# A change to a kernel

A Trainium2 kernel in Tile. Each change is traced through the code before it is run; then its result is given, and at the end why.

## The inputs

From the reference program:

~~~python
D_MODEL = 1024
BATCH = 1
SEQ = 512
DEPTH = 2
HEAD_DIM = 64
ROT_DIM = HEAD_DIM // 4
ROPE_THETA = 500000.0
BLOCK_Q = 128
NORM_EPS = 1e-6
D_FF = 2816
DIL_PAIRS = ((128, 1), (512, 4), (2048, 16))
A_GROUPS = len(DIL_PAIRS)
A_SLOTS = 6
B_HEADS = 8
B_KV = 2
B_REP = B_HEADS // B_KV
CMP_BLOCK = 32
CMP_STRIDE = 16
CMP_HIDDEN = 2 * HEAD_DIM
SEL_BLOCK = 64
N_SELECT = 16
WINDOW = 512
FORCE_SCORE = 1e4
C_HEADS = 6
A_WIDTH = A_SLOTS * HEAD_DIM
B_WIDTH = B_HEADS * HEAD_DIM
C_WIDTH = C_HEADS * HEAD_DIM
MIX_WIDTH = A_WIDTH + B_WIDTH + C_WIDTH
A_IN = 3 * A_GROUPS * A_WIDTH
B_Q_IN = B_WIDTH
B_KV_IN = 3 * 2 * B_KV * HEAD_DIM
B_GATE_IN = 3 * B_HEADS
B_IN = B_Q_IN + B_KV_IN + B_GATE_IN
C_IN = 3 * C_WIDTH
IN_WIDTH = A_IN + B_IN + C_IN
kernel_name = 'hybrid_dilated_nsa_stickbreak_macaron'
_drawn_inputs = setup_inputs
def setup_inputs(seed: int = 0) -> dict:
    key = jax.random.key(seed)
    ks = jax.random.split(key, 24)
    def nrm(k, shape, fan_in):
        return jax.random.normal(k, shape, jnp.float32) * (fan_in ** -0.5)
    def gain(k, shape):
        return 1.0 + 0.01 * jax.random.normal(k, shape, jnp.float32)
    L = DEPTH
    x = jax.random.normal(ks[0], (BATCH, SEQ, D_MODEL), jnp.float32)
    offset = jax.random.randint(ks[1], (BATCH, 1), 0, 1024)
    positions = (offset + jnp.arange(SEQ, dtype=jnp.int32)[None, :]).astype(jnp.int32)
    return {
        'x': x,
        'positions': positions,
        'norm_ffn1': gain(ks[2], (L, D_MODEL)),
        'ffn1_w1': nrm(ks[3], (L, D_MODEL, D_FF), D_MODEL),
        'ffn1_w3': nrm(ks[4], (L, D_MODEL, D_FF), D_MODEL),
        'ffn1_w2': nrm(ks[5], (L, D_FF, D_MODEL), D_FF),
        'norm_mix': gain(ks[6], (L, D_MODEL)),
        'w_in': nrm(ks[7], (L, D_MODEL, IN_WIDTH), D_MODEL),
        'cmp_pe_k': 0.1 * jax.random.normal(ks[8], (L, CMP_BLOCK, HEAD_DIM), jnp.float32),
        'cmp_w1_k': nrm(ks[9], (L, CMP_BLOCK * HEAD_DIM, CMP_HIDDEN), CMP_BLOCK * HEAD_DIM),
        'cmp_w2_k': nrm(ks[10], (L, CMP_HIDDEN, HEAD_DIM), CMP_HIDDEN),
        'cmp_pe_v': 0.1 * jax.random.normal(ks[11], (L, CMP_BLOCK, HEAD_DIM), jnp.float32),
        'cmp_w1_v': nrm(ks[12], (L, CMP_BLOCK * HEAD_DIM, CMP_HIDDEN), CMP_BLOCK * HEAD_DIM),
        'cmp_w2_v': nrm(ks[13], (L, CMP_HIDDEN, HEAD_DIM), CMP_HIDDEN),
        'w_gate': nrm(ks[14], (L, D_MODEL, 3 * D_MODEL), D_MODEL),
        'w_up': nrm(ks[15], (L, MIX_WIDTH, D_MODEL), B_WIDTH),
        'w_out': nrm(ks[16], (L, D_MODEL, D_MODEL), D_MODEL),
        'norm_ffn2': gain(ks[17], (L, D_MODEL)),
        'ffn2_w1': nrm(ks[18], (L, D_MODEL, D_FF), D_MODEL),
        'ffn2_w3': nrm(ks[19], (L, D_MODEL, D_FF), D_MODEL),
        'ffn2_w2': nrm(ks[20], (L, D_FF, D_MODEL), D_FF),
        'norm_final': gain(ks[21], (D_MODEL,)),
    }
def setup_inputs(seed=0):
    import zlib
    import numpy as np
    out = dict(_drawn_inputs(seed))
    spreads = {}
    factors = {'norm_ffn1': 8.0,
     'norm_mix': 8.0,
     'cmp_pe_k': 8.0,
     'cmp_pe_v': 14.064,
     'norm_ffn2': 8.0,
     'norm_final': 30.101}
    for name, (base, spread) in spreads.items():
        noise = np.random.default_rng([zlib.crc32(name.encode()), seed]).standard_normal(out[name].shape)
        drawn = base * np.exp(spread * noise) if base else spread * noise
        out[name] = jnp.asarray(drawn.astype(out[name].dtype))
    for name, factor in factors.items():
        out[name] = (out[name] * factor).astype(out[name].dtype)
    return out
~~~

## The kernel

This version passes the check below. Parts that the changes do not touch are left out, as marked.

~~~python
from collections import deque
from contextlib import ExitStack
import concourse.bass as bass
import concourse.tile as tile
from concourse import mybir
from concourse._compat import with_exitstack
F32 = mybir.dt.float32
F32R = mybir.dt.float32r
I32 = mybir.dt.int32
AF = mybir.ActivationFunctionType
ALU = mybir.AluOpType
AX = mybir.AxisListType
S = 512
D = 1024
KD = D // 128
DFF = 2816
HALVES = ((0, 12), (12, 10))
A_IN = 3456
B_IN0 = A_IN
C_IN0 = A_IN + 512 + 768 + 24
EPS = 1e-6
NEG = -1.0e30
INV_FREQ = (1.0, 0.1939227432012558, 0.03760603070259094, 0.007292664609849453, 0.0014142135623842478,
            0.00027424818836152554, 5.3182957344688475e-05, 1.0313385246263351e-05)
MAGIC = 12582912.0
CHUNK = 1024
# ... lines 27 to 29 left out
    for _ in range(parts - 1):
# ... lines 31 to 41 left out
    def __init__(self, make, need=None, gap=0.0, tiles=0, pt=False):
        self.make, self.need, self.gap, self.tiles, self.pt = make, need, gap, tiles, pt
        self.t_fin = self.p_fin = not pt
        self.due, self.kind = 0.0, ""
class Trunk:
    def __init__(self, ctx, tc, ins, out):
        self.ctx, self.tc, self.nc, self.ins, self.out = ctx, tc, tc.nc, ins, out
        self.done, self.obs = set(), {}
        self.clock = 0.0
        PS = bass.MemoryType.PSUM
        pool = lambda name, **kw: ctx.enter_context(tc.tile_pool(name=name, **kw))
# ... lines 53 to 57 left out
        self.dp = pool("dp", bufs=2, space=bass.MemoryType.DRAM)
# ... lines 59 to 62 left out
    def mm(self, out, lhsT, rhs, start, stop, **kw):
        n = 1
        for d in rhs.shape[1:]:
            n *= d
        if rhs.dtype == F32R and n >= 256:
            self.clock += n / 2.4
        else:
            self.clock += max(200.0, 4 * n / 2.4)
        self.nc.tensor.matmul(out, lhsT, rhs, start=start, stop=stop, **kw)
    def acc(self):
        return self.acc_p.tile([128, 512], F32, tag="acc", name="acc")
    def sps(self):
        return self.s_p.tile([128, 512], F32, tag="s", name="sps")
    def tps(self):
        return self.t_p.tile([128, 512], F32, tag="t", name="tps")
    def ops(self):
        return self.o_p.tile([128, 512], F32, tag="o", name="ops")
    def ctile(self, shape, dt, name):
        return self.cst.tile(shape, dt, name=name, tag=name)
    def transpose(self, out, in_):
        n = in_.shape[0]
        self.clock += 107.0
        self.nc.tensor.transpose(out, in_, self.ident[:n, :n])
    def constants(self):
        nc = self.nc
        self.ident = self.ctile([128, 128], F32, "ident")
        self.ones = self.ctile([128, 2], F32, "ones")
        self.eps = self.ctile([128, 1], F32, "eps")
        nc.vector.memset(self.ident, 1.0)
        nc.vector.memset(self.ones, 1.0)
        nc.vector.memset(self.eps, EPS)
        nc.gpsimd.affine_select(self.ident, self.ident, pattern=[[-1, 128]], compare_op=ALU.is_equal,
                                fill=0.0, base=0, channel_multiplier=1)
    def load_x(self):
        nc, ins = self.nc, self.ins
        with self.tc.tile_pool(name="xp", bufs=4) as xp:
            xt = []
            for j in range(4):
                t = xp.tile([128, D], F32, tag="x", name="x")
                nc.sync.dma_start(t, ins["x"][0, j * 128:(j + 1) * 128, :])
                xt.append(t)
            gr = xp.tile([128, 128], F32, tag="gr", name="gr", bufs=1)
# ... lines 105 to 114 left out
            for k in range(KD):
# ... lines 116 to 118 left out
                t = self.hp.tile([128, 512], F32, tag="h", name="h")
# ... lines 120 to 123 left out
    def mix_constants(self):
        nc = self.nc
        ct = self.ctile
        with self.tc.tile_pool(name="cw", bufs=1) as cw:
            def W(name, shape=(128, 64)):
                return cw.tile(list(shape), F32, tag=name, name=name)
            pi = cw.tile([128, 8], I32, tag="pi", name="pi")
# ... lines 131 to 143 left out
            TWO_PI = 2.0 * math.pi
            PARTS = _split(TWO_PI, 8, 1 + 1)
            PARTS = [PARTS[0]] + _split(PARTS[1], 12, 2)
            def rnd(dst, src, mul):
                nc.vector.tensor_scalar(dst, src, mul, MAGIC, op0=ALU.mult, op1=ALU.add)
                nc.vector.tensor_scalar(dst, dst, -MAGIC, None, op0=ALU.add)
            def fma(dst, a, c, b):
                nc.vector.scalar_tensor_tensor(dst, a, c, b, op0=ALU.mult, op1=ALU.add)
            k = W("k")
            def reduce(x):
                rnd(k, x, 1.0 / TWO_PI)
                for p in PARTS:
                    fma(x, k, -p, x)
# ... lines 157 to 175 left out
            PIF = 3.1415925
# ... lines 177 to 187 left out
            self.Mbig = ct([128, 512], F32, "Mbig")
            nc.gpsimd.memset(self.Mbig, 0.0)
            nc.gpsimd.affine_select(self.Mbig[:, 384:512], self.Mbig[:, 384:512], pattern=[[-1, 128]],
                                    compare_op=ALU.is_ge, fill=NEG, base=0, channel_multiplier=1)
            self.M0 = ct([128, 256], F32, "M0")
            nc.gpsimd.memset(self.M0, 0.0)
            nc.gpsimd.affine_select(self.M0[:, 0:128], self.M0[:, 0:128], pattern=[[1, 128]],
                                    compare_op=ALU.is_ge, fill=NEG, base=0, channel_multiplier=-1)
            nc.gpsimd.affine_select(self.M0[:, 128:256], self.M0[:, 128:256], pattern=[[-1, 128]],
                                    compare_op=ALU.is_ge, fill=NEG, base=0, channel_multiplier=1)
            self.cmask = ct([128, 4], F32, "cmask")
# ... lines 199 to 205 left out
            self.M12 = ct([128, 256], F32, "M12")
            nc.gpsimd.tensor_copy(self.M12[:, 0:128], self.Mbig[:, 384:512])
            nc.vector.tensor_scalar(self.M12[:, 128:256], ps[:, :128], 1.0, -NEG, op0=ALU.subtract, op1=ALU.mult)
            nc.vector.tensor_tensor(self.M12[:, 128:256], self.M12[:, 128:256], self.Mbig[:, 384:512], op=ALU.add)
            self.selT = ct([128, 4, 128], F32, "selT")
            self.sel = ct([128, 4, 128], F32, "sel")
            nc.gpsimd.memset(self.selT, 1.0)
            nc.gpsimd.memset(self.sel, 1.0)
            nc.gpsimd.affine_select(self.selT, self.selT, pattern=[[-32, 4], [-1, 32], [0, 4]],
                                    compare_op=ALU.is_equal, fill=0.0, base=0, channel_multiplier=1)
            nc.gpsimd.affine_select(self.sel, self.sel, pattern=[[128, 4], [-4, 128]],
                                    compare_op=ALU.is_ge, fill=0.0, base=0, channel_multiplier=1)
            nc.gpsimd.affine_select(self.sel, self.sel, pattern=[[-128, 4], [4, 128]],
                                    compare_op=ALU.is_ge, fill=0.0, base=3, channel_multiplier=-1)
            self.MC = ct([128, 4, 32], F32, "MC")
            self.MC1 = ct([128, 4, 32], F32, "MC1")
            for t, v, fill in ((self.MC, 0.0, NEG), (self.MC1, 1.0, 0.0)):
                nc.gpsimd.memset(t, v)
                nc.gpsimd.affine_select(t, t, pattern=[[128, 4], [-16, 32]], compare_op=ALU.is_ge,
                                        fill=fill, base=-31, channel_multiplier=1)
    def stat_add(self, k, h):
        nc = self.nc
        if k == 0:
            self.ss = self.rp.tile([128, 512], F32, tag="ss", name="ss", bufs=1)
            nc.gpsimd.tensor_tensor(self.ss, h, h, op=ALU.mult)
        else:
            t = self.rp.tile([128, 512], F32, tag="hr", name="sq", bufs=2)
            nc.gpsimd.tensor_tensor(t, h, h, op=ALU.mult)
            nc.gpsimd.tensor_tensor(self.ss, self.ss, t, op=ALU.add)
    def rstd(self):
        nc = self.nc
# ... lines 237 to 242 left out
        tile_ = lambda n: self.rp.tile([128, 8], F32, tag=n, name=n, bufs=2)
        ms, r, t, rq = tile_("ms"), tile_("r"), tile_("rt"), tile_("rq")
        nc.vector.tensor_scalar(ms, ps[:, 0:8], 1.0 / D, EPS, op0=ALU.mult, op1=ALU.add)
        nc.scalar.activation(r, ms, AF.Ln)
        nc.scalar.activation(r, r, AF.Exp, scale=-0.5)
        nc.vector.tensor_tensor(t, ms, r, op=ALU.mult)
        nc.vector.tensor_tensor(t, t, r, op=ALU.mult)
        nc.vector.tensor_scalar(t, t, -0.5, 1.5, op0=ALU.mult, op1=ALU.add)
# ... lines 251 to 253 left out
    def rbcast(self):
        nc = self.nc
        ps = self.tps()
        for j in range(4):
            self.mm(ps[:, j * 128:(j + 1) * 128], self.r[:, j:j + 1].to_broadcast([128, 128]),
                             self.ident, start=True, stop=True)
        self.Rb = self.rp.tile([128, 512], F32, tag="Rb", name="Rb", bufs=1)
        nc.scalar.activation(self.Rb, ps, AF.Copy)
    def norm(self, gi):
        nc = self.nc
        self.gh, self.gl = [], []
        for k in range(KD):
            g = self.G[:, gi * 8 + k:gi * 8 + k + 1]
            hi = self.gp.tile([128, 512], F32R, tag="gh", name="gh")
            lo = self.gp.tile([128, 512], F32R, tag="gl", name="gl")
            nc.scalar.activation(hi, self.h[k], AF.Copy, scale=g)
            nc.vector.scalar_tensor_tensor(lo, self.h[k], g, hi.bitcast(F32), op0=ALU.mult, op1=ALU.subtract)
            self.gh.append(hi)
            self.gl.append(lo)
    def wsplit(self, srcs, nk, n):
        nc = self.nc
        m = nk * n
        raw = self.wp.tile([128, CHUNK], F32, tag="raw", name="raw", bufs=3)
        v = raw[:, :m].rearrange("p (k c) -> p k c", k=nk)
        for c0, cn, src in srcs:
            nc.sync.dma_start(v[:, :, c0:c0 + cn], src.rearrange("(k p) c -> p k c", p=128))
        hi = self.wp.tile([128, CHUNK], F32R, tag="whi", name="whi", bufs=2)
        lo = self.wp.tile([128, CHUNK], F32R, tag="wlo", name="wlo", bufs=2)
        nc.scalar.activation(hi[:, :m], raw[:, :m], AF.Copy)
        nc.vector.tensor_tensor(lo[:, :m], raw[:, :m], hi[:, :m].bitcast(F32), op=ALU.subtract)
        return (hi[:, :m].rearrange("p (k c) -> p k c", k=nk), lo[:, :m].rearrange("p (k c) -> p k c", k=nk))
    def start_stream(self, *queues):
        self.queues = [[iter(q), None] for q in queues]
        self.job = self.cur = self.run = None
        self.fetch()
# ... lines 289 to 303 left out
    def step(self):
        if self.run is None:
            if self.cur is None:
                self.fetch()
                if self.cur is None:
                    return False
            use, w = self.cur
            self.fetch()
            self.run = use(*w)
        if next(self.run, 1):
            self.run = None
        return True
    def until(self, cond):
        while not cond():
            if not self.step():
                raise RuntimeError("the stream of weights is stuck")
    def weave(self, units):
        pend, act = deque(units), []
        launch = self.clock
        def may(i):
            u = act[i]
            older = [o for o in act[:i] if o.pt]
            if u.kind == "t":
                return all(o.t_fin for o in older) and sum(not o.p_fin for o in older) < 2
            return u.kind != "p" or all(o.p_fin for o in older)
        def resume(u):
            r = next(u.gen, None)
            if r is None:
                act.remove(u)
            else:
                u.kind, u.due = r[0], self.clock + r[1]
        while pend or act:
# ... lines 336 to 353 left out
            self.clock = max(self.clock, min(times))
    def proj(self, W, r0, kcuts, c0, xs, post, pre=None, ready=None, after=()):
        ps, nk = [], sum(kcuts)
        def entries():
            k0 = 0
            for ci, kn in enumerate(kcuts):
                def use(hi, lo, k0=k0, kn=kn, ci=ci):
                    if k0 == 0:
                        if pre:
                            pre()
                        ps.extend((self.acc(), self.acc()))
                    xh, xl = xs()
                    for j, p in enumerate(ps):
                        cs = slice(j * 128, (j + 1) * 128)
                        for k in range(kn):
                            g = k0 + k
                            self.mm(p, hi[:, k, cs], xh[g], start=(g == 0), stop=False)
                            self.mm(p, hi[:, k, cs], xl[g], start=False, stop=False)
                            self.mm(p, lo[:, k, cs], xh[g], start=False, stop=(g == nk - 1))
                            if k < kn - 1 or j == 0:
                                yield 0
                    if ci < len(after):
                        after[ci]()
                    if k0 + kn == nk:
                        post(ps)
                    yield 1
                yield [(0, 256, W[r0 + k0 * 128:r0 + (k0 + kn) * 128, c0:c0 + 256])], kn, 256, use
                k0 += kn
        return ready, entries()
    def ffn(self, l, w1, w3, w2, gi):
        nc = self.nc
        w1, w3, w2 = (self.ins[n][l] for n in (w1, w3, w2))
        G = lambda: (self.gh, self.gl)
        st = {}
        def begin():
            self.norm(gi)
            st["cm"] = self.tc.tile_pool(name=f"ffn{gi}", bufs=1)
            st["fp"] = st["cm"].__enter__()
        for half, (f0, nf) in enumerate(HALVES):
            hh, hl = [], []
            for fq in range(nf // 2):
                c0 = (f0 + 2 * fq) * 128
                v = []
                def post1(ps, v=v):
                    for p in ps:
                        fp = st["fp"]
                        a = fp.tile([128, 512], F32, tag="a", name="a", bufs=2)
                        t = fp.tile([128, 512], F32, tag="t", name="t", bufs=2)
                        vv = fp.tile([128, 512], F32, tag="v", name="v", bufs=2)
                        nc.vector.tensor_tensor(a, p, self.Rb, op=ALU.mult)
                        nc.scalar.activation(t, a, AF.Tanh, scale=0.5)
                        nc.vector.scalar_tensor_tensor(vv, t, 1.0, a, op0=ALU.add, op1=ALU.mult)
                        nc.gpsimd.tensor_tensor(vv, vv, self.Rb, op=ALU.mult)
                        v.append(vv)
                def post3(ps, v=v, hh=hh, hl=hl):
                    for p, vv in zip(ps, v):
                        fp = st["fp"]
                        w = fp.tile([128, 512], F32, tag="w", name="w", bufs=2)
                        hi = fp.tile([128, 512], F32R, tag="hh", name="hh", bufs=12)
                        lo = fp.tile([128, 512], F32R, tag="hl", name="hl", bufs=12)
                        nc.vector.tensor_tensor(w, p, vv, op=ALU.mult)
                        nc.scalar.activation(hi, w, AF.Copy)
                        nc.vector.tensor_tensor(lo, w, hi.bitcast(F32), op=ALU.subtract)
                        hh.append(hi)
                        hl.append(lo)
# ... lines 419 to 424 left out
                def post2(ps, mq=mq, half=half):
                    for j, p in enumerate(ps):
                        m = 2 * mq + j
                        nc.vector.scalar_tensor_tensor(self.h[m], p, 0.25, self.h[m], op0=ALU.mult, op1=ALU.add)
                        if half == 1:
                            self.stat_add(m, self.h[m])
                    if half == 1 and mq == 3:
                        st["cm"].__exit__(None, None, None)
                        self.done.add(("ffn", gi))
                yield self.proj(w2, f0 * 128, cuts, mq * 256, lambda hh=hh, hl=hl: (hh, hl), post2)
    def project_in(self, l, cols, kn, dil, evac, pre=None, post=None, ready=None, after=()):
        W = self.ins["w_in"][l]
# ... lines 437 to 486 left out
    def st(self, dt, name):
        return self.mp.tile([128, 512], dt, tag="st", name=name, bufs=12)
    def trans4(self, view):
        ps = self.tps()
        for j in range(4):
            self.transpose(ps[:, j * 128:(j + 1) * 128], view(j))
        return ps
    def q_stacks(self, view):
        nc = self.nc
        ps = self.trans4(view)
        out = []
        for h in range(2):
            t = self.st(F32R, "qs")
            own = slice(64 * h, 64 * h + 64)
            oth = slice(64 - 64 * h, 128 - 64 * h)
            nc.scalar.activation(t[own], ps[own], AF.Copy)
            nc.vector.tensor_tensor(t[oth], ps[own], t[own].bitcast(F32), op=ALU.subtract)
            out.append(t)
        return out
    def k_dup(self, view):
        nc = self.nc
        ps = self.trans4(view)
        hi, lo = self.st(F32R, "kh"), self.st(F32R, "kl")
        nc.scalar.activation(hi, ps, AF.Copy)
        nc.vector.tensor_tensor(lo, ps, hi.bitcast(F32), op=ALU.subtract)
        return hi, lo
    def scores(self, ps, q, k, i, n):
        self.mm(ps, q[:, i * 128:(i + 1) * 128], k[0][:, :n], start=True, stop=False)
        self.mm(ps, q[:, i * 128:(i + 1) * 128], k[1][:, :n], start=False, stop=True)
    def v_split(self, V2, j, ps, heads, r):
        nc = self.nc
        src = ps.rearrange("p (h d) -> p h d", d=64)
        hi, lo = V2[:, j, :heads, 0:64], V2[:, j, :heads, 64:128]
        nc.scalar.activation(hi, src, AF.Copy, scale=r)
        nc.vector.scalar_tensor_tensor(lo, src, r, hi.bitcast(F32), op0=ALU.mult, op1=ALU.subtract)
    def attend(self, U, u, q, k, chain, V2, h, O, new, first, last, end):
# ... lines 523 to 543 left out
        for b in range(0, len(blocks), 2):
            T = self.tps()
# ... lines 546 to 553 left out
            else:
                c0 = 0
                ph = self.mp.tile([128, 512], F32R, tag="ph", name="ph", bufs=1)
                pl = self.mp.tile([128, 512], F32R, tag="pl", name="pl", bufs=1)
# ... lines 558 to 577 left out
    def head_out(self, O, h, of):
        nc = self.nc
        t = self.et("ot")[0:64]
        nc.scalar.activation(t, O[64:128, :], AF.Copy)
        nc.vector.tensor_tensor(of[64 * h:64 * h + 64, :], O[0:64, :], t, op=ALU.add)
    def o_split(self, src):
        nc = self.nc
        hi = self.mp.tile([128, 512], F32R, tag="oh", name="oh", bufs=5)
        lo = self.mp.tile([128, 512], F32R, tag="ol", name="ol", bufs=5)
        nc.scalar.activation(hi, src, AF.Copy)
        nc.vector.tensor_tensor(lo, src, hi.bitcast(F32), op=ALU.subtract)
        return hi, lo
    def c_inputs(self, l, p):
        nc = self.nc
        c = self.cin[p] = {}
        def pre():
            if p == 0:
                self.begin_mix(l)
            c["nq"] = self.mp.tile([128, 4, 128], F32, tag="oh", name="cq", bufs=5)
            c["nk"] = self.mp.tile([128, 4, 256], F32, tag="nat", name="ck", bufs=2)
            c["v"] = self.mp.tile([128, 4, 2, 128], F32R, tag="v2", name="v2", bufs=3)
        def evac(j, ps):
            r, rq = self.r[:, j:j + 1], self.rq[:, j:j + 1]
            nc.scalar.activation(c["nq"][:, j, :], ps[:, 0:128], AF.Copy, scale=rq)
            nc.scalar.activation(
                c["nk"][:, j, :].rearrange("p (h r d) -> p h r d", h=2, r=2),
                ps[:, 128:256].rearrange("p (h d) -> p h d", h=2)[:, :, None, :].to_broadcast([128, 2, 2, 64]),
                AF.Copy, scale=r)
            self.v_split(c["v"], j, ps[:, 256:384], 2, r)
        return self.project_in(l, [(C_IN0 + t * 384 + p * 128, 128) for t in range(3)], 2, False, evac, pre,
                               lambda: self.done.add(("c", l, p)),
                               after=(lambda: None, self.rstd, lambda: None, self.rbcast) if p == 0 else ())
    def c_prep(self, l, p):
        def make(U):
            c = self.cin[p]
            c["k"] = []
            yield "", 1500
            for h in range(2):
                c["k"].append(self.k_dup(lambda j: c["nk"][:, j, 128 * h:128 * h + 128]))
                yield "", 2000
                if h == 0:
                    c["q"] = self.q_stacks(lambda j: c["nq"][:, j, :])
                    yield "", 2000
            self.done.add(("cp", l, p))
        return Unit(make, need=lambda: ("c", l, p) in self.done)
    def c_unit(self, l, p, h, u):
        nc = self.nc
        def chain(i, S_, e):
            n = 128 * (i + 1)
            f = self.et("f")[:, :n]
            for t, sgn, fill in ((f, -1.0, 1.0), (e, 1.0, 0.0)):
                nc.scalar.activation(t, S_, AF.Sigmoid, scale=sgn)
                nc.gpsimd.affine_select(t[:, i * 128:], t[:, i * 128:], pattern=[[-1, 128]], compare_op=ALU.is_gt,
                                        fill=fill, base=0, channel_multiplier=1)
            nc.vector.tensor_tensor_scan(f[:, ::-1], f[:, ::-1], f[:, ::-1], 1.0, op0=ALU.mult, op1=ALU.min)
            nc.gpsimd.tensor_tensor(e[:, 0:n - 1], e[:, 0:n - 1], f[:, 1:n], op=ALU.mult)
        chain.delay = (4500, 6000)
        def make(U):
            c = self.cin[p]
            def first(O):
                if u == 0:
                    O["t"] = self.ops()
                    O["new"] = True
            def end(O):
                if u == 1:
                    if h == 0:
                        c["of"] = self.mp.tile([128, 512], F32, tag="of", name="of", bufs=1)
                    self.head_out(O["t"], h, c["of"])
                    O["free"] = self.clock + 2500
                    if h == 1:
                        self.oc.append(self.o_split(c["of"]))
                        self.done.add(("co", l, p))
                        if p == 2:
                            self.done.add(("cdone", l))
            yield from self.attend(U, u, c["q"][h], c["k"][h], chain, c["v"], h, self.O, u == 0, first, True, end)
        return Unit(make, need=lambda: ("cp", l, p) in self.done, gap=4500 if u else 3000, tiles=4 if u else 3,
                    pt=True)
    def et(self, name):
        return self.mp.tile([128, 512], F32, tag="e", name=name, bufs=6 + 1)
    def gate(self, l, mx, mq, out, ready=None):
        nc = self.nc
        def post(ps):
            for j, p in enumerate(ps):
                t = out(j)
                nc.vector.tensor_tensor(t, p, self.Rb, op=ALU.mult)
                nc.scalar.activation(t, t, AF.Tanh, scale=0.5)
        return self.proj(self.ins["w_gate"][l], 0, (4, 4), mx * D + mq * 256, lambda: (self.gh, self.gl), post,
                         ready=ready)
    def up(self, l, r0, mq, o, post, ready=None):
        n = o["n"]
        return self.proj(self.ins["w_up"][l], r0, (n,), mq * 256,
                         lambda: ([a for a, _ in o["t"]], [b for _, b in o["t"]]), post, ready=ready)
    def gates_first(self, l):
        def out(j, mq):
            y = self.hp.tile([128, 512], F32, tag="h", name="y")
            self.y.append(y)
            return y
        for mq in range(4):
            yield self.gate(l, 2, mq, lambda j, mq=mq: out(j, mq),
                            lambda mq=mq: (("mixing", l) if mq < 1 else ("co", l, 1) if mq < 2 else ("cmp", l)) in self.done)
    def up_first(self, l, o, ready):
        nc = self.nc
        for mq in range(4):
            def post(ps, mq=mq):
                for j in range(2):
                    y = self.y[2 * mq + j]
                    nc.vector.scalar_tensor_tensor(y, y, 1.0, ps[j], op0=ALU.add, op1=ALU.mult)
            yield self.up(l, 896, mq, o, post, ready)
    def merge(self, l, mx, r0, o, ready):
        nc = self.nc
        for mq in range(4):
            ts = []
            def out(j, ts=ts):
                t = self.mp.tile([128, 512], F32, tag="gt", name="gt", bufs=2)
                ts.append(t)
                return t
            def post(ps, mq=mq, ts=ts):
                for j in range(2):
                    y = self.y[2 * mq + j]
                    nc.vector.scalar_tensor_tensor(ts[j], ts[j], 1.0, ps[j], op0=ALU.add, op1=ALU.mult)
                    nc.gpsimd.tensor_tensor(y, y, ts[j], op=ALU.add)
                if mq == 3:
                    self.done.add(("merge", l, mx))
            yield self.gate(l, mx, mq, out, lambda mq=mq: ready(mq))
            yield self.up(l, r0, mq, o, post)
    def project_out(self, l):
        nc = self.nc
        yh, yl, h = [], [], []
        def pre():
            for k in range(KD):
                hi = self.gp.tile([128, 512], F32R, tag="gh", name="yh")
                lo = self.gp.tile([128, 512], F32R, tag="gl", name="yl")
                nc.scalar.activation(hi, self.y[k], AF.Copy)
                nc.vector.tensor_tensor(lo, self.y[k], hi.bitcast(F32), op=ALU.subtract)
                yh.append(hi)
                yl.append(lo)
        for mq in range(4):
            def post(ps, mq=mq):
                for j in range(2):
                    m = 2 * mq + j
                    t = self.rp.tile([128, 512], F32, tag="hr", name="hr", bufs=2)
                    nc.sync.dma_start(t, self.spill[:, m, :])
                    hn = self.hp.tile([128, 512], F32, tag="h", name="h")
                    nc.vector.scalar_tensor_tensor(hn, ps[j], 0.5, t, op0=ALU.mult, op1=ALU.add)
                    h.append(hn)
                    self.stat_add(m, hn)
                if mq == 3:
                    self.h = h
                    self.done.add(("out", l))
            yield self.proj(self.ins["w_out"][l], 0, (4, 4), mq * 256, lambda: (yh, yl), post,
                            pre=pre if mq == 0 else None,
                            ready=lambda: ("merge", l, 0) in self.done and ("merge", l, 1) in self.done)
    def b_inputs(self, l):
        nc = self.nc
        b = self.b
        def pre_q():
            b["q"] = [self.mp.tile([128, 4, 128], F32, tag="nq", name="natq", bufs=4) for _ in range(4)]
        def evac_q(j, ps):
            for p in range(4):
                nc.scalar.activation(b["q"][p][:, j, :], ps[:, p * 128:(p + 1) * 128], AF.Copy,
                                     scale=self.rq[:, j:j + 1])
        yield self.project_in(l, [(B_IN0, 512)], 2, False, evac_q, pre_q)
        b["v"], b["k"], b["nk"] = [], [None, None], []
        for br in range(2):
            def pre(br=br):
                if br == 0:
                    b["v"] = [self.mp.tile([128, 4, 2, 128], F32R, tag="v2", name="vb", bufs=3) for _ in range(2)]
                    b["natc"] = self.mp.tile([128, 4, 256], F32, tag="nat", name="natc", bufs=2)
                    b["gl"] = self.mp.tile([128, 4, 24], F32, tag="gl", name="glog", bufs=1)
                b["nk"].append(self.mp.tile([128, 4, 2, 2, 64], F32, tag="nat", name="natk", bufs=2))
            def evac(j, ps, br=br):
                r = self.r[:, j:j + 1]
                if br == 0:
                    nc.scalar.activation(b["natc"][:, j, :], ps[:, 0:256], AF.Copy, scale=r)
                    ps = ps[:, 256:512]
                else:
                    nc.vector.tensor_scalar(b["gl"][:, j, :], ps[:, 256:280], r, None, op0=ALU.mult)
                nc.scalar.activation(b["nk"][br][:, j], ps[:, 0:128].rearrange("p (g d) -> p g d", g=2)[:, :, None, :]
                                     .to_broadcast([128, 2, 2, 64]), AF.Copy, scale=r)
                self.v_split(b["v"][br], j, ps[:, 128:256], 2, r)
            def post(br=br):
                if br == 1:
                    glf = b["gl"].rearrange("p t n -> p (t n)")
                    nc.scalar.activation(glf, glf, AF.Tanh, scale=0.5)
                    nc.vector.tensor_scalar(glf, glf, 0.5, 0.5, op0=ALU.mult, op1=ALU.add)
                    b["g"] = b["gl"].rearrange("p t (h b) -> p t h b", b=3)
                self.done.add(("b", l, br))
            need = (("bk", l, 0),) if br else (("cp", l, 2), ("co", l, 1))
            ready = lambda need=need: all(f in self.done for f in need)
            yield self.project_in(l, [((B_IN0 + 512, 512), (B_IN0 + 1024, 280))[br]], 2, False, evac, pre, post, ready)
    def b_keys(self, l, br):
        def make(U):
            b = self.b
            nk = b["nk"][br]
            self.rope(nk.rearrange("p t g r d -> p t (g r) d"), False, 4)
            yield "", 4500
            b["k"][br] = []
            for g in range(2):
                b["k"][br].append(self.k_dup(lambda j: nk[:, j, g].rearrange("p r d -> p (r d)")))
                if br == 0 and g == 1:
                    self.done.add(("bk", l, 0))
                yield "", 2000
            self.done.add(("bk", l, br))
        return Unit(make, need=lambda: ("b", l, br) in self.done, tiles=2)
    def b_stacks(self, l, p):
        def make(U):
            yield "", 0
            self.b["qs"][p] = self.q_stacks(lambda j: self.b["q"][p][:, j, :])
            yield "", 2000
            self.done.add(("qs", l, p))
        return Unit(make, need=lambda: ("cq", l, p // 2) in self.done)
    def b_compress(self, l):
        nc, ins = self.nc, self.ins
        def make(U):
            b, mp = self.b, self.mp
            hid = []
            for kv in range(2):
                ps = self.trans4(lambda j: b["natc"][:, j, kv * 128:(kv + 1) * 128])
                F = [self.et("cf")[:, 0:496].rearrange("p (t g c) -> p t g c", t=8, g=2) for _ in range(2)]
# ... lines 797 to 808 left out
                for q in range(4):
                    w = mp.tile([128, 4, 128], F32, tag=("oh", "ol")[q % 2], name="cw1", bufs=5)
                    nc.sync.dma_start(w, w1[q * 512:(q + 1) * 512, :].rearrange("(t p) d -> p t d", p=128))
                    ws.append(w)
                yield "", 5000
# ... lines 814 to 817 left out
                y = mp.tile([128, 62], F32, tag="cy", name="cy", bufs=1)
                u = mp.tile([128, 62], F32, tag="cu", name="cu", bufs=1)
# ... lines 820 to 824 left out
                hd = mp.tile([128, 2, 31], F32, tag=f"hid{kv}", name="hid", bufs=1)
# ... lines 826 to 828 left out
            w2 = mp.tile([128, 3, 64], F32, tag="cw2", name="cw2", bufs=1)
# ... lines 830 to 839 left out
            kc = mp.tile([128, 2, 2, 32], F32, tag="kc", name="kc", bufs=1)
# ... lines 841 to 845 left out
            vc = mp.tile([128, 2, 128], F32R, tag="vc", name="vc", bufs=1)
# ... lines 847 to 857 left out
    def b_cmp_probs(self, l, g):
        nc = self.nc
        def make(U):
# ... lines 861 to 878 left out
            small = lambda n: mp.tile([128, 4, 4], F32, tag=n, name=n, bufs=2)
# ... lines 880 to 894 left out
            ph = mp.tile([128, 512], F32R, tag="pch", name="pch", bufs=1)
            pl = mp.tile([128, 512], F32R, tag="pcl", name="pcl", bufs=1)
# ... lines 897 to 899 left out
        def need():
            d = self.done
            return ("cmp", l) in d and ("bk", l, 1) in d and (g == 0 or ("cqfree", l) in d)
        return Unit(make, need=need, tiles=3)
    def b_unit(self, l, h, br, u):
        nc = self.nc
        pair, hh, g = h // 2, h % 2, h // 4
        def chain(i, S_, e):
            n = 128 * (i + 1)
            sm = self.mp.tile([128, 4], F32, tag="sm", name="sm", bufs=6)
            nc.vector.tensor_tensor_reduce(e, S_, self.Mbig[:, 512 - n:], op0=ALU.add, op1=ALU.min, scale=-1.0,
                                           scalar=3.0e38, accum_out=sm[:, 0:1])
            nc.scalar.activation(e, e, AF.Exp, bias=sm[:, 0:1], scale=-1.0, accum_out=sm[:, 1:2])
            nc.vector.reciprocal(sm[:, 2:3], sm[:, 1:2])
            nc.gpsimd.tensor_scalar(e, e, sm[:, 2:3], self.b["g"][:, i, h, br + 1:br + 2], op0=ALU.mult, op1=ALU.mult)
        chain.delay = (4500, 4500 * 1.3)
        def make(U):
            b = self.b
            def first(O):
                if br == 0 and u == 0:
                    O["t"] = self.ops()
                O["new"] = False
                if br == 0:
                    rows = slice(32 * (h % 4), 32 * (h % 4) + 32)
                    o, vc = O["t"][:, u * 256:(u + 1) * 256], b["vc"][rows, g, :]
                    for n, x in enumerate(b["pc"][g]):
                        self.mm(o, vc, x[rows, u * 256:(u + 1) * 256], start=(u == 0 and n == 0), stop=False,
                                skip_group_check=True)
            def end(O):
                if h == 3 and br == 0 and u == 1:
                    self.done.add(("cqfree", l))
                if br == 1 and u == 1:
                    if hh == 0:
                        b["of"] = self.mp.tile([128, 512], F32, tag="of", name="of", bufs=1)
                    self.head_out(O["t"], hh, b["of"])
                    O["free"] = self.clock + 2500
                    if hh == 1:
                        self.ob.append(self.o_split(b["of"]))
                        if h == 7:
                            self.done.add(("bdone", l))
# ... lines 940 to 943 left out
    def a_inputs(self, l, p):
        nc = self.nc
        a = self.ain[p] = {"nat": [None] * 3, "v": [None] * 3, "qk": [None] * 3}
        for g in (1, 2, 0):
            dil = g > 0
            def pre(g=g):
                a["nat"][g] = self.mp.tile([128, 4, 256], F32, tag="nat", name="nata", bufs=2)
                if g < 2:
                    a["vd"] = self.mp.tile([128, 2, 4, 128], F32, tag="v2", name="va", bufs=3)
                a["v"][g] = a["vd"][:, 1 if g == 2 else 0]
            def evac(j, ps, g=g, dil=dil):
                r = self.r[:, 4 * dil + j:4 * dil + j + 1]
                nc.scalar.activation(a["nat"][g][:, j, :], ps[:, 0:256], AF.Copy, scale=r)
                nc.vector.tensor_scalar(a["v"][g][:, j, :], ps[:, 256:384], r, None, op0=ALU.mult)
            def post(g=g, dil=dil):
                self.rope(a["nat"][g].rearrange("p t (h d) -> p t h d", d=64), dil, 4)
                self.done.add(("a", l, p, g))
# ... lines 961 to 996 left out
    def a_unit(self, l, p):
        nc = self.nc
        def make(U):
            mp = self.mp
            qk, vs = self.ain[p]["qk"], self.ain[p]["v"]
            sm = mp.tile([128, 32], F32, tag="asm", name="asm", bufs=1)
# ... lines 1003 to 1005 left out
            for h in range(2):
                rows = slice(64 * h, 64 * h + 64)
                for grp in (1, 0):
                    for ip in range(2):
                        ps = self.sps()
                        e = mp.tile([128, 512], F32, tag="nq", name="ea", bufs=4) if h else self.et("ea")
# ... lines 1012 to 1041 left out
            sn = mp.tile([128, 4, 4], F32, tag="asn", name="asn", bufs=1)
# ... lines 1043 to 1045 left out
            d = mp.tile([128, 4, 4, 2], F32, tag="ad", name="ad", bufs=1)
            nc.vector.tensor_tensor(d[:, 2], n0, n12, op=ALU.min)
            nc.vector.tensor_tensor(d[:, 0], d[:, 2], n0, op=ALU.subtract)
            nc.vector.tensor_tensor(d[:, 1], d[:, 2], n12, op=ALU.subtract)
            nc.scalar.activation(d[:, 0:2], d[:, 0:2], AF.Exp)
            nc.vector.tensor_tensor(d[:, 2], d[:, 0], l0, op=ALU.mult)
            nc.vector.tensor_tensor(d[:, 3], d[:, 1], l12, op=ALU.mult)
            nc.vector.tensor_tensor(d[:, 2], d[:, 2], d[:, 3], op=ALU.add)
            nc.vector.reciprocal(d[:, 2], d[:, 2])
            nc.vector.tensor_tensor(d[:, 0], d[:, 0], d[:, 2], op=ALU.mult)
            nc.vector.tensor_tensor(d[:, 1], d[:, 1], d[:, 2], op=ALU.mult)
            y = mp.tile([128, 4, 4, 2], F32, tag="ay", name="ay", bufs=1)
            nc.vector.tensor_tensor(y, d[:, 1, :, None, :].to_broadcast([128, 4, 4, 2]),
                                    self.cmask[:, None, :, None].to_broadcast([128, 4, 4, 2]), op=ALU.mult)
            w12 = mp.tile([128, 4, 2], F32, tag="aw", name="aw", bufs=1)
            def scale(e, cs, w):
                nc.gpsimd.tensor_scalar(e[:, cs], e[:, cs], w, 1.0, op0=ALU.mult, op1=ALU.mult)
            def weigh(grp, h, ip):
                for iq in range(2):
                    i = 2 * ip + iq
                    cs = slice(iq * 256 + (128 if grp == 0 and i == 0 else 0), iq * 256 + 256)
                    scale(es[grp, h, ip], cs, w12[:, i, h:h + 1] if grp else d[:, 0, i, h:h + 1])
            for h in range(2):
                for ip in range(2):
# ... lines 1070 to 1079 left out
            O = self.ops()
# ... lines 1081 to 1083 left out
            def pv(h, grp, ip, lo, pa):
                rows = slice(64 * h, 64 * h + 64)
                for c in range(lo, 512, 128):
                    iq, b = divmod(c // 128, 2)
                    i = 2 * ip + iq
                    if grp == 0:
                        self.mm(Ov[rows, i], vs[0][:, i - 1 + b, rows], pa[:, c:c + 128],
                                start=(ip == 0 and c == lo), stop=False, skip_group_check=True)
                    else:
                        self.mm(O[rows, i * 128:(i + 1) * 128], vs[1 + b][:, i, rows], pa[:, c:c + 128],
                                start=False, stop=(ip == 1 and c == 384), skip_group_check=True)
            for n, (h, grp, ip) in enumerate(todo):
                T = self.tps()
# ... lines 1097 to 1099 left out
                pa = mp.tile([128, 512], F32, tag=("ph", "pl")[n % 2], name="pa", bufs=1)
# ... lines 1101 to 1114 left out
    def o_split_dil(self, O, p):
        nc = self.nc
        if p:
            hi, lo = self.pz[p - 1]
        else:
            hi = self.mp.tile([128, 512], F32R, tag="oh", name="oh", bufs=5)
            lo = self.mp.tile([128, 512], F32R, tag="ol", name="ol", bufs=5)
        src = O.rearrange("p (c m) -> p m c", c=4)
        hv, lv = (t.rearrange("p (m c) -> p m c", c=4) for t in (hi, lo))
        nc.scalar.activation(hv, src, AF.Copy)
        nc.vector.tensor_tensor(lv, src, hv.bitcast(F32), op=ALU.subtract)
        return hi, lo
    def begin_mix(self, l):
        nc = self.nc
        self.norm(2 + l)
        self.spill = self.dp.tile([128, KD, 512], F32, tag="spill", name="spill")
        for k in range(KD):
            nc.sync.dma_start(self.spill[:, k, :], self.h[k])
        self.mixcm = self.tc.tile_pool(name=f"mix{l}", bufs=1)
        self.mp = mp = self.mixcm.__enter__()
        self.done.add(("mixing", l))
        self.pz = []
        for u in range(2):
            ph = mp.tile([128, 512], F32R, tag=f"pzh{u}", name="pzh")
            pl = mp.tile([128, 512], F32R, tag=f"pzl{u}", name="pzl")
            nc.vector.memset(ph[:, 0:128].bitcast(F32), 0.0)
            nc.vector.memset(pl[:, 0:128].bitcast(F32), 0.0)
            self.pz.append((ph, pl))
    def mix_jobs(self, l):
        self.y, self.oc, self.ob, self.oa = [], self.obs.setdefault((l, "c"), []), self.obs.setdefault(l, []), []
        self.cin, self.ain, self.O, self.b = {}, {}, {}, {"qs": {}, "pc": {}}
        has = lambda *f: (lambda: f in self.done)
        for p in range(3):
            yield self.c_inputs(l, p)
        yield from self.b_inputs(l)
        for p in range(3):
            yield from self.a_inputs(l, p)
        yield from self.merge(l, 0, 0, {"n": 3, "t": self.oa}, lambda mq: ("adone", l) in self.done)
        yield from self.project_out(l)
    def side_jobs(self, l):
        yield from self.gates_first(l)
        yield from self.up_first(l, {"n": 3, "t": self.obs.setdefault((l, "c"), [])}, lambda: ("cdone", l) in self.done)
        yield from self.merge(l, 1, 384, {"n": 4, "t": self.obs.setdefault(l, [])},
                              lambda mq: ("bdone" if mq < 2 else "ap2", l) in self.done)
    def mix_units(self, l):
        self.until(lambda: ("c", l, 0) in self.done)
        cu = lambda p, h, u: self.c_unit(l, p, h, u)
        units = [self.c_prep(l, 0)]
        for p in range(3):
            units += [cu(p, 0, 0), cu(p, 0, 1)]
            units += [self.c_prep(l, p + 1)] if p < 2 else [self.b_keys(l, 0), self.b_compress(l)]
            units += [cu(p, 1, 0), cu(p, 1, 1)]
        units += [self.b_keys(l, 1), self.b_cmp_probs(l, 0), self.b_stacks(l, 0)]
        for pair in range(4):
            for hh in range(2):
                h = 2 * pair + hh
                for br in range(2):
                    for u in range(2):
                        units.append(self.b_unit(l, h, br, u))
                    if hh == 1 and br == 0 and pair < 3:
                        if pair == 1:
                            units.append(self.b_cmp_probs(l, 1))
                        units.append(self.b_stacks(l, pair + 1))
        for p in range(3):
            units += [self.a_prep(l, p), self.a_unit(l, p)]
        self.weave(units)
        self.until(lambda: ("merge", l, 0) in self.done and ("merge", l, 1) in self.done)
        self.mixcm.__exit__(None, None, None)
        self.until(lambda: ("out", l) in self.done)
    def finish(self):
        nc = self.nc
        self.rstd()
        with self.tc.tile_pool(name="fin", bufs=1) as fp:
            hg = []
            for k in range(KD):
                t = fp.tile([128, 512], F32, tag=f"f{k}", name="hf")
# ... lines 1191 to 1193 left out
                else:
                    nc.scalar.activation(t, self.h[k], AF.Copy, scale=g)
                hg.append(t)
            for j in range(4):
                o = fp.tile([128, D], F32, tag="o", name="o", bufs=2)
                for q in range(2):
                    ps = self.acc()
                    for k in range(4):
                        self.transpose(ps[:, k * 128:(k + 1) * 128], hg[q * 4 + k][:, j * 128:(j + 1) * 128])
                    nc.scalar.activation(o[:, q * 512:(q + 1) * 512], ps, AF.Copy, scale=self.r[:, j:j + 1])
                nc.sync.dma_start(self.out[0, j * 128:(j + 1) * 128, :], o)
def _rem_2pi(n):
    from fractions import Fraction
    tp = 2 * Fraction(314159265358979323846264338327950288419716939937510582097494, 10 ** 59)
    return float(n - tp * round(n / tp))
def trunk(tc, ins, out, depth=2):
    with ExitStack() as ctx:
        t = Trunk(ctx, tc, ins, out)
        def jobs():
            for l in range(depth):
                yield from t.ffn(l, "ffn1_w1", "ffn1_w3", "ffn1_w2", l)
                yield from t.mix_jobs(l)
                yield from t.ffn(l, "ffn2_w1", "ffn2_w3", "ffn2_w2", 4 + l)
        ctx.enter_context(tc.manual_schedule(engines={mybir.EngineType.PE}))
        t.constants()
# ... lines 1219 to 1227 left out
_INS = ["x", "positions", "norm_ffn1", "ffn1_w1", "ffn1_w3", "ffn1_w2", "norm_mix", "w_in", "cmp_pe_k", "cmp_w1_k",
        "cmp_w2_k", "cmp_pe_v", "cmp_w1_v", "cmp_w2_v", "w_gate", "w_up", "w_out", "norm_ffn2", "ffn2_w1", "ffn2_w3",
        "ffn2_w2", "norm_final"]
def kernel(**inputs):
    import numpy as _np
    import concourse.bacc as _bacc
    import concourse.tile as _tile
    from concourse.bass_utils import run_bass_kernel_spmd as _run
    nc = _bacc.Bacc("TRN2", target_bir_lowering=False, num_devices=1)
    arrays, ins = {}, {}
    for name in _INS:
        a = _np.ascontiguousarray(_np.asarray(inputs[name]))
        arrays[f"in_{name}_dram"] = a
        ins[name] = nc.dram_tensor(f"in_{name}_dram", a.shape, mybir.dt.from_np(a.dtype), kind="ExternalInput").ap()
    out = nc.dram_tensor("out_0_dram", (1, S, D), F32, kind="ExternalOutput").ap()
# ... lines 1243 to 1247 left out
~~~

## The check

Each version is built for the chip and then run in the instruction-level simulator with its race detector on. The run must end, and the outputs must be finite and agree with the reference within bounds. A version can fail by a data race, a semaphore race, a deadlock, NaN or inf, wrong values, a read of memory that it has not written, or a refusal by the build. The simulator fills memory that was never written with NaN and refuses most reads of bytes that still belong to an earlier tile. Tile gives a tile its slot at its first write; tiles of one tag take their slots in the order in which the code first writes them, while other ready work may be reordered; a deadlock over slots is found when the kernel is built. The race detector takes semaphore waits and drains, with what follows from them, as order. Queue order serves between TensorE's matmuls and transposes, except in the row-tile case below; on another engine it does not order a compute instruction's write after an earlier compute instruction's read, whatever the distance. It also counts as data races, when nothing orders them, two engines on one PSUM bank and 32-partition quadrant, reads included; two matmuls from different row tiles of one tiling mode into one bank and quadrant; and two Pool instructions in which different Q7 cores both read or both write the same 16 partitions, the cores being counted from each operand's start partition. A wait on an engine's compute instruction covers its earlier compute instructions. Most reads of SBUF or PSUM bytes last written under another tensor's name are refused, padding included.

## Change 1, to the kernel above

~~~diff
--- before.py
+++ after.py
@@ -243,8 +243,7 @@
         tile_ = lambda n: self.rp.tile([128, 8], F32, tag=n, name=n, bufs=2)
         ms, r, t, rq = tile_("ms"), tile_("r"), tile_("rt"), tile_("rq")
         nc.vector.tensor_scalar(ms, ps[:, 0:8], 1.0 / D, EPS, op0=ALU.mult, op1=ALU.add)
-        nc.scalar.activation(r, ms, AF.Ln)
-        nc.scalar.activation(r, r, AF.Exp, scale=-0.5)
+        nc.gpsimd.tensor_scalar(r, ms, -0.5, None, op0=ALU.pow)
         nc.vector.tensor_tensor(t, ms, r, op=ALU.mult)
         nc.vector.tensor_tensor(t, t, r, op=ALU.mult)
         nc.vector.tensor_scalar(t, t, -0.5, 1.5, op0=ALU.mult, op1=ALU.add)
@@ -654,19 +653,21 @@
                     pt=True)
     def et(self, name):
         return self.mp.tile([128, 512], F32, tag="e", name=name, bufs=6 + 1)
-    def gate(self, l, mx, mq, out, ready=None):
+    def gate(self, l, mx, mq, out, ready=None, keep=None):
         nc = self.nc
         def post(ps):
             for j, p in enumerate(ps):
                 t = out(j)
                 nc.vector.tensor_tensor(t, p, self.Rb, op=ALU.mult)
                 nc.scalar.activation(t, t, AF.Tanh, scale=0.5)
+                if keep:
+                    keep(j, t)
         return self.proj(self.ins["w_gate"][l], 0, (4, 4), mx * D + mq * 256, lambda: (self.gh, self.gl), post,
                          ready=ready)
-    def up(self, l, r0, mq, o, post, ready=None):
+    def up(self, l, r0, mq, o, post, ready=None, load=None):
         n = o["n"]
         return self.proj(self.ins["w_up"][l], r0, (n,), mq * 256,
-                         lambda: ([a for a, _ in o["t"]], [b for _, b in o["t"]]), post, ready=ready)
+                         lambda: ([a for a, _ in o["t"]], [b for _, b in o["t"]]), post, pre=load, ready=ready)
     def gates_first(self, l):
         def out(j, mq):
             y = self.hp.tile([128, 512], F32, tag="h", name="y")
@@ -674,7 +675,7 @@
             return y
         for mq in range(4):
             yield self.gate(l, 2, mq, lambda j, mq=mq: out(j, mq),
-                            lambda mq=mq: (("mixing", l) if mq < 1 else ("co", l, 1) if mq < 2 else ("cmp", l)) in self.done)
+                            lambda mq=mq: (("mixing", l) if mq < 4 else ("co", l, 1) if mq < 2 else ("cmp", l)) in self.done)
     def up_first(self, l, o, ready):
         nc = self.nc
         for mq in range(4):
@@ -683,14 +684,26 @@
                     y = self.y[2 * mq + j]
                     nc.vector.scalar_tensor_tensor(y, y, 1.0, ps[j], op0=ALU.add, op1=ALU.mult)
             yield self.up(l, 896, mq, o, post, ready)
+    def gt(self):
+        return self.mp.tile([128, 512], F32, tag="gt", name="gt", bufs=2)
+    def gates_ahead(self, l, mx, n):
+        nc = self.nc
+        for mq in range(n):
+            g = self.dp.tile([128, 2, 512], F32, tag=f"gate{mx}{mq}", name="gate")
+            self.gates[mx, mq] = g
+            def keep(j, t, g=g):
+                nc.scalar.dma_start(g[:, j, :], t)
+            yield self.gate(l, mx, mq, lambda j: self.gt(), lambda: ("mixing", l) in self.done, keep)
     def merge(self, l, mx, r0, o, ready):
         nc = self.nc
         for mq in range(4):
             ts = []
             def out(j, ts=ts):
-                t = self.mp.tile([128, 512], F32, tag="gt", name="gt", bufs=2)
-                ts.append(t)
-                return t
+                ts.append(self.gt())
+                return ts[-1]
+            def load(mq=mq, ts=ts):
+                for j in range(2):
+                    nc.sync.dma_start(out(j, ts), self.gates[mx, mq][:, j, :])
             def post(ps, mq=mq, ts=ts):
                 for j in range(2):
                     y = self.y[2 * mq + j]
@@ -698,8 +711,11 @@
                     nc.gpsimd.tensor_tensor(y, y, ts[j], op=ALU.add)
                 if mq == 3:
                     self.done.add(("merge", l, mx))
-            yield self.gate(l, mx, mq, out, lambda mq=mq: ready(mq))
-            yield self.up(l, r0, mq, o, post)
+            if (mx, mq) in self.gates:
+                yield self.up(l, r0, mq, o, post, lambda mq=mq: ready(mq), load)
+            else:
+                yield self.gate(l, mx, mq, out, lambda mq=mq: ready(mq))
+                yield self.up(l, r0, mq, o, post)
     def project_out(self, l):
         nc = self.nc
         yh, yl, h = [], [], []
@@ -1142,6 +1158,7 @@
             self.pz.append((ph, pl))
     def mix_jobs(self, l):
         self.y, self.oc, self.ob, self.oa = [], self.obs.setdefault((l, "c"), []), self.obs.setdefault(l, []), []
+        self.gates = {}
         self.cin, self.ain, self.O, self.b = {}, {}, {}, {"qs": {}, "pc": {}}
         has = lambda *f: (lambda: f in self.done)
         for p in range(3):
@@ -1153,7 +1170,9 @@
         yield from self.project_out(l)
     def side_jobs(self, l):
         yield from self.gates_first(l)
+        yield from self.gates_ahead(l, 1, 4)
         yield from self.up_first(l, {"n": 3, "t": self.obs.setdefault((l, "c"), [])}, lambda: ("cdone", l) in self.done)
+        yield from self.gates_ahead(l, 0, 3)
         yield from self.merge(l, 1, 384, {"n": 4, "t": self.obs.setdefault(l, [])},
                               lambda mq: ("bdone" if mq < 2 else "ap2", l) in self.done)
     def mix_units(self, l):
~~~

### Trace

1. Hunks in order.
- `rstd`: the Ln and Exp activations become one `nc.gpsimd.tensor_scalar(r, ms, -0.5, None, op0=ALU.pow)`. Tiles `ms` and `r` are [128, 8] F32 in SBUF.
- `gate` gains `keep(j, t)` after the Tanh. `up` gains `load`, passed as `pre`.
- `gates_first`: `mq < 1` becomes `mq < 4`, so all four gates wait only on `("mixing", l)`. Tag "h".
- New `gt()` (tag "gt", bufs=2, as before) and `gates_ahead`: DRAM tiles `gate{mx}{mq}` [128, 2, 512], stored by ScalarE-issued DMA.
- `merge`: reloads stored gates into "gt" tiles by `nc.sync` DMA and skips the gate projection where `(mx, mq) in self.gates`.
- `mix_jobs`: `self.gates = {}`.
- `side_jobs`: `gates_ahead(l, 1, 4)` before `up_first`, `gates_ahead(l, 0, 3)` after it.

2. Is the pow instruction legal in memory and value? `ms` is written by VectorE from `ps[:, 0:8]` into an `rp` tile, so Pool touches no PSUM. `ms` is a mean of squares plus EPS, positive, so the power -0.5 is finite, and the Newton lines after it remain. Input and output both start at partition 0, so each Q7 core reads and writes its own 16 partitions. Neighbours on Pool include `stat_add`'s ops on `ss` and "hr" tiles, which are other tensors. The removed activations took their tile dependencies with them; VectorE's `tensor_tensor(t, ms, r)` now waits on Pool instead of ScalarE.

3. Is pow legal as a `tensor_scalar` op on Pool? The Trainium skill does not say. The printed kernel uses Pool `tensor_scalar` only with `ALU.mult` and two operands, and the architecture page assigns transcendentals to ScalarE. The check builds each version for the chip, so the op has to pass code generation's operand rules. No line closes this: it stays open as a refusal at the first `rstd`.

4. Does `self.gates` exist before `gates_ahead` writes it? `mix_jobs` sets it when its generator is first advanced. `fetch` and the part of `trunk` that starts the queues are left out. `side_jobs` first yields four `gates_first` jobs that need `("mixing", l)`. That flag is added in `begin_mix`, called from `c_inputs`'s `pre`, after the prologue of `mix_jobs`. `gates_ahead`'s body starts only when the generator is advanced past gate mq=3, which in a queue taken in order follows at least one released gate. So the dictionary is the current layer's, and layer 1 gets a fresh one.

5. Slots of tag "h" with all eight `y` early. `begin_mix` runs `norm` and the spill DMAs `self.spill[:, k, :] <- self.h[k]` before the flag is added. These are the last printed readers of the old `h` tiles. A `y` tile takes its slot at the `tensor_tensor` in `post`, which waits for the release of an `h` tile. The passing code already held eight `y` at once, later. The release depends on ops issued earlier, so no cycle arises here. `post` reads `self.Rb`, which `rbcast` replaces in the `after` tuple of `c_inputs` p=0.

6. Could an early gate use the stale `Rb`? Gate mq=0 already ran on `("mixing", l)`. The flag is set within the c-input job's first chunk; `rbcast` runs after chunk index 3 of that same job. `self.job` and `self.cur` are single, which points to one job streamed at a time, but `fetch` is left out. If whole jobs are streamed, every gate `post` follows `rbcast`, and mq=1..3 and the `gates_ahead` posts come later than mq=0's in the same queue. That order closes it.

7. "gt" slots in `gates_ahead(l, 1, 4)`. mq=0: j=0 takes slot A, j=1 takes slot B. Each has a VectorE write, a ScalarE Tanh in place, then a DMA to `g[:, j, :]`. mq=1, j=0 waits for A's store to finish, which depends on nothing later. mq=3 behaves likewise. The DMA is F32 to F32, SBUF to DRAM, with contiguous rows of 2 KiB, legal on the ACT queue. Both halves of `g` are written before any load. DRAM growth is 7 tiles a layer × 2 layers × 512 KiB; SBUF is unchanged.

8. `merge` with stored gates, mx=1. For mq=0..3, `load` runs in `pre` at `k0 == 0`, fills both slots by DMA, and `post` reads `ts[0]`, `ts[1]` in the same job, since `kcuts` is `(n,)`. Both slots are freed by Pool's `tensor_tensor(y, y, ts[j])`. `out(j, ts)` appends to the right list. The read of DRAM follows the store through the tile dependency on `g`. `ready(mq)` moved onto the `up` job, so `o["t"]` is full when `xs()` runs. Column offsets `mx * D + mq * 256` equal those of the replaced gates.

9. Race on the membership test for mx=0. The main queue's `merge(l, 0, ...)` tests `(0, mq) in self.gates` when its generator is advanced, after `a_inputs` p=2. `self.gates[0, mq] = g` is set when the side generator is advanced, before the gate has run. Could the load precede the store? The `up` job needs `("adone", l)`; the gate needs only `("mixing", l)`, and it follows `up_first`, released at `("cdone", l)`. The C units precede all B and A units in `mix_units`, so the three gates have about 32 B units of time to stream. A miss would fall to the `else` branch and still be right. An unwritten read is unlikely.

10. Can the two queues deadlock on two "gt" slots? Main mq=3 for mx=0 takes gate then up as separate jobs, holding both slots between them. If the side queue's merge 1 `up` ran between, its loads would wait for slots freed only after later TensorE work, under the manual PE order. The loads block only that job's `post`, but `post` holds two "acc" tiles. The passing code guarded this by giving `up` no `ready`, and the `else` branch keeps that form. Merge 1 needs "bdone" or "ap2", both set before "adone". A blocked load on the Sync queue could also hold weight DMAs behind it, yet its slot is freed by the previous job's `post`, whose weights were fetched earlier. Queue priority is left out; a deadlock is possible but not shown.

11. Order of `y` updates: `up_first` multiplies `y` before merge 1 adds, within the side queue. Merge 0 waits for "adone", far after "cdone". Values are preserved.

12. Weighing. The gate rescheduling traces clean on the printed lines; its riskiest access, the reload from `self.gates[mx, mq]`, likely follows the stores in `keep`. Slot deadlock in step 10 is a minor possibility. The pow on Pool from step 3 does not depend on schedule and would be met at the build, before any run. No printed line supports its legality, so the forecast is a refusal by the build, with a pass as the next most likely result.

Verdict before the run: the build refuses it (chance of passing: 42 in 100).

### Result

The version was refused by the build.

~~~text
AssertionError: tensor_scalar on nc.gpsimd: op0=pow and op1=bypass must each be one of bypass, add, subtract, mult, max, min, is_equal, is_gt, is_ge, is_le, is_lt, the Pool engine's TENSOR_SCALAR op set (neuron-cc: NCC_IXCG966 "Instruction engine check failed (Pool)"; a bit-vector op pair is a Vector-engine-only form there, NCC_IBIR766). not_equal and the bit-vector ops run on nc.vector.tensor_scalar; divide, pow, mod and abs_max on neither engine's tensor_scalar
  line 317, in until: if not self.step():
  line 312, in step: if next(self.run, 1):
  line 375, in use: after[ci]()
  line 246, in rstd: nc.gpsimd.tensor_scalar(r, ms, -0.5, None, op0=ALU.pow)
~~~

## Trying a fix

Step 3 left this fault open. The message settles it: `op0=pow` is outside the Pool `TENSOR_SCALAR` set and is refused at line 246 of `rstd`, reached through `after[ci]()`. It bars pow from either engine's `tensor_scalar`, so the repair must compute `ms` to the power -0.5 by ScalarE's Ln and Exp again.

~~~diff
--- before.py
+++ after.py
@@ -244,5 +244,6 @@
         ms, r, t, rq = tile_("ms"), tile_("r"), tile_("rt"), tile_("rq")
         nc.vector.tensor_scalar(ms, ps[:, 0:8], 1.0 / D, EPS, op0=ALU.mult, op1=ALU.add)
-        nc.gpsimd.tensor_scalar(r, ms, -0.5, None, op0=ALU.pow)
+        nc.scalar.activation(r, ms, AF.Ln)
+        nc.scalar.activation(r, r, AF.Exp, scale=-0.5)
         nc.vector.tensor_tensor(t, ms, r, op=ALU.mult)
         nc.vector.tensor_tensor(t, t, r, op=ALU.mult)
~~~

The only printed use of `ALU.pow` disappears, and the Ln and Exp pair passed in the kernel before the change. The stored gates remain and have not yet been built as a whole. Their stores fill both halves of each DRAM tile before the later reload, and SBUF sizes stay equal. The remaining risk is an interleaving in the left-out `fetch` that holds both "gt" slots across queues, or reloads a gate before its store; both look unlikely. Chance of passing: 82 in 100.

The patched version passed the check.

The pass confirms that the pow line was the only fault the check met; the patched version was not run on a chip. The patch cures the fault and gives up the Pool form of `rstd`, one part of the change. The cause's "must compute" is too strong: the Trainium skill's page "ScalarE: Activation LUTs" also gives VectorE's reciprocal followed by a `Sqrt` ACTIVATE.

## Why change 1 failed

The deciding rule comes from the build's assertion: each ALU op of a `tensor_scalar` must lie in the set that the issuing engine accepts. Here `op1` passes and `op0` does not. The assertion fires while the instruction is being traced, before any schedule exists. What protected these lines before was that `rstd` took the power with two ScalarE activations and gave Pool no part in it.

On a chip. The build refuses this version, so no program exists and nothing reaches a chip.

The trace in hindsight. Step 3 decided it, and left it open as a refusal; its "uses Pool `tensor_scalar` only with `ALU.mult`" holds for the two printed uses, in `b_unit` and `a_unit`. Step 9's "The C units precede all B and A units" is too wide: `mix_units` puts `b_keys(l, 0)` and `b_compress(l)` before the last two C units. It holds for the 32 `b_unit` entries and the A units, and it did not bear on the result. Steps 4, 6, 9 and 10 rested on the left-out `fetch`, `trunk` and queue priority. The patched version differs from the failing one only in `rstd` and keeps `gates_ahead`, the reloads and the early `y` tiles, so the stale `Rb`, unwritten-gate and "gt" slot-deadlock doubts did not show in its build and simulation.

To carry over. When a change adds a `tensor_scalar`, changes its ops or moves it to another engine, check each ALU op against the op set that the chosen engine's `tensor_scalar` accepts; the message excludes pow, divide, mod and abs_max on both Pool and VectorE.
